# A change to a kernel

A Trainium2 kernel in raw Bass. Each change is traced through the code before it is run; then its result is given, and at the end why.

## The inputs

From the reference program:

~~~python
D_MODEL = 1024
BATCH = 1
SEQ = 512
DEPTH = 2
CHUNK = 64
NORM_EPS = 1e-6
FFN_HALF = 0.5
D_FF = 2816
A_HEAD_DIM = 64
A_WIDTH = D_MODEL // 2
A_HEADS = A_WIDTH // A_HEAD_DIM
W_LORA = 64
A_LORA = 64
G_LORA = 128
GN_EPS = 64e-5
A_PROJ = 3 * A_WIDTH + W_LORA + A_LORA + G_LORA
A_SPLITS = (A_WIDTH, 2 * A_WIDTH, 3 * A_WIDTH, 3 * A_WIDTH + W_LORA,
            3 * A_WIDTH + W_LORA + A_LORA)
B_WIDTH = D_MODEL // 2
B_BLOCKS = 8
B_BLOCK_DIM = B_WIDTH // B_BLOCKS
CONV_WIDTH = 4
LRU_C = 8.0
IN_PROJ = A_PROJ + 2 * B_WIDTH
C_HEAD_DIM = 64
C_HEADS = D_MODEL // C_HEAD_DIM
C_WIDTH = C_HEADS * C_HEAD_DIM
Q_BLOCK = 128
HEAD_DIM = 64
A_GROUPS = 4
A_WIDTH_2 = A_GROUPS * HEAD_DIM
A_CHUNK = 128
B_HEADS = 4
B_WIDTH_2 = B_HEADS * HEAD_DIM
RET_CHUNK = 128
ROPE_BASE = 10000.0
C_HEADS_2 = 8
C_KV_HEADS = 2
C_WIDTH_2 = C_HEADS_2 * HEAD_DIM
C_KV_WIDTH = C_KV_HEADS * HEAD_DIM
CMP_BLOCK = 32
CMP_STRIDE = 16
SEL_BLOCK = 64
N_SEL = 8
WINDOW = 512
CONV_WIDTH_2 = 3
def setup_inputs(seed=0):
    out = dict(first_inputs(seed))
    for name, value in second_inputs(seed + 1).items():
        if name != "x":
            out[name + "_2"] = value
    return out
def setup_inputs(seed=0):
    import zlib
    import numpy as np
    out = dict(_drawn_inputs(seed))
    spreads = {}
    factors = {'l0_k_k': 3.532, 'l0_gate_a_b': 8.0, 'l0_gate_x_b': 8.0}
    for name, (base, spread) in spreads.items():
        noise = np.random.default_rng([zlib.crc32(name.encode()), seed]).standard_normal(out[name].shape)
        drawn = base * np.exp(spread * noise) if base else spread * noise
        out[name] = __import__('jax').numpy.asarray(drawn.astype(out[name].dtype))
    for name, factor in factors.items():
        out[name] = (out[name] * factor).astype(out[name].dtype)
    return out
~~~

## The kernel

This version passes the check below. Parts that the changes do not touch are left out, as marked.

~~~python
import numpy as np
import concourse.bass as bass
from concourse import mybir
from contextlib import ExitStack
F32 = mybir.dt.float32
F32R = mybir.dt.float32r
ALU = mybir.AluOpType
ACT = mybir.ActivationFunctionType
AX = mybir.AxisListType.X
T = 512
D = 1024
DFF = 2816
NF = 22
CH = 8
NRAW = 4
NSPL = 4
ADA_EVERY = 3
N_ADA = 96
ALPHA = 4.0 ** 0.25
def param_columns():
    cols = []
# ... lines 22 to 31 left out
    at, out = 0, {}
# ... lines 33 to 36 left out
PC, NPC = param_columns()
# ... lines 38 to 46 left out
def constants():
# ... lines 48 to 82 left out
    at, where, arr = 0, {}, []
# ... lines 84 to 90 left out
FFN1, MIX0, FFN2, FFN3, MIX1, FFN4, HYB0, CONV0, HYB1, CONV1 = range(10)
NAMES = {FFN1: "l0_ffn1", FFN2: "l0_ffn2", FFN3: "l1_ffn1", FFN4: "l1_ffn2"}
# ... lines 93 to 99 stand in the diff
    def did(self, *events):
        self.count += 1
        for event in events:
            self.table[event] = (self.handle.name, self.count)
        return self.handle
# ... lines 105 to 107 left out
    def wait_ge(self, *events):
        for event in events:
            if not self.table:
                continue
            name, count = self.table[event]
            if self.passed.get(name, 0) < count:
                self.passed[name] = count
                self.engine.wait_ge(self.handles[name], count)
# ... lines 116 to 118 left out
        self.at, self.where, self.former = 0, {}, {}
# ... lines 120 to 131 left out
    def before(self, *name):
        return self.former[name]
# ... lines 134 to 139 left out
PROJ0 = [14, 15, 16, 17, 18, 19, 20, 21, 12, 13, 4, 5, 6, 7, 0, 1, 2, 3, 8, 9, 10, 11]
# ... lines 141 to 146 stand in the diff
def build(nc, a, order, known):
    ctx = ExitStack()
    with ctx:
# ... lines 150 to 157 left out
        def place(name, cols, dt=F32, at=None):
            if at is None:
                at = cur[0]
                cur[0] += -(-cols * 4 // 32) * 32
            return nc.alloc_sbuf_tensor_at(name, [128, cols], dt, offset=at), at
        X, _ = place("X", 8 * T)
        RAW, _ = place("RAW", NRAW * CH * 128)
        SPH, _ = place("SPH", NSPL * CH * 128, F32R)
        SPL, _ = place("SPL", NSPL * CH * 128, F32R)
        HH, h_at = place("HH", 8 * T, F32R)
        HL, _ = place("HL", 8 * T, F32R)
        Yh, _ = place("Yh", 8 * T, at=h_at)
        AH, a_at = place("AH", NF * T, F32R)
        AL, _ = place("AL", NF * T, F32R)
        WK, _ = place("WK", 2 * NF * T, at=a_at)
        SCR, _ = place("SCR", 5 * T)
        ACC, _ = place("ACC", T)
        RS, _ = place("RS", T)
        ADA, _ = place("ADA", 1024)
        PCT, _ = place("PCT", NPC)
# ... lines 178 to 183 stand in the diff
        SCRX = SML[:, 16:48]
        assert cur[0] <= nc.sbuf_usable_end, cur[0] - nc.sbuf_usable_end
        banks = [ctx.enter_context(nc.psum_tensor(f"ps{i}", [128, 512], F32)) for i in range(8)]
        pe_done, act_done = signal("s_tensor_done"), signal("s_scalar_done")
        dve_done, pool_done = signal("s_vector_done"), signal("s_gpsimd_done")
# ... lines 189 to 202 left out
        def hp(k, lo=0, hi=T):
            return HH[:, k * T + lo:k * T + hi], HL[:, k * T + lo:k * T + hi]
        def pc(name, i=0, n=1):
            return PCT[:, PC[name] + i:PC[name] + i + n]
        def xt(k):
            return X[:, k * T:(k + 1) * T]
# ... lines 209 to 214 left out
        def modc(l, o, k, n=1):
            return MOD[:, l * 48 + o * 8 + k:l * 48 + o * 8 + k + n]
        IDENT, MEANM, BD = CST[:, 0:128], CST[:, 128:256], CST[:, 256:384]
        ONE, EPS6, EPS5, EPSG = SML[:, 0:1], SML[:, 1:2], SML[:, 2:3], SML[:, 3:4]
        def item_of(n):
            return n + min(n // 2, N_ADA)
# ... lines 221 to 235 left out
        def hyb_places(s):
# ... lines 237 to 240 left out
            H.update(C1=C1, PERM=C1[:, 0:128], CAUS=C1[:, 128:256], COS=C1[:, 256:768], SIN=C1[:, 768:1280],
# ... lines 242 to 250 left out
                     PT=[WK[:, (29 + 3 * i) * T:(29 + 3 * i) * T + 1280] for i in range(2)],
# ... lines 252 to 257 stand in the diff
            return [("ysc", s - 1, 6), ("ysc", s - 1, 7)] if s else []
        def hyb_done(s):
            return [("nsl", s, 3)]
        ps = Ring([b for b in banks])
        scr = Ring([SCR[:, i * T:(i + 1) * T] for i in range(5)])
# ... lines 263 to 498 left out
        def tensor_program(e):
            w = Waits(e, handles, known)
            tile = [0]
            def begin_chunk(c):
# ... lines 503 to 509 stand in the diff
                    mm.then_inc(pe_done.did(("adamm", b)))
            def blocks(name, k0, c0, n=1):
                c, p = tile[0] // CH, tile[0] % CH
                if p == 0:
                    begin_chunk(c)
                for i in range(n):
                    order.append((name, k0, c0 + 128 * i))
                tile[0] += n
                o = (c % NSPL) * 1024 + p * 128
                used = [("used", c)] if tile[0] % CH == 0 else []
                return SPH[:, o:o + 128 * n], SPL[:, o:o + 128 * n], used
            def wmm(out, block, rhs, start, stop, *done):
                wh, wl, used = blocks(*block)
                e.matmul(out, wh, rhs[0], start=start, stop=False)
                e.matmul(out, wh, rhs[1], start=False, stop=False)
                mm = e.matmul(out, wl, rhs[0], start=False, stop=stop)
                if used or done:
# ... lines 527 to 538 stand in the diff
                    wmm(ps["proj", s, i][:], (wname, k * 128, c0), hp(k), k == 0, k == 7,
                        *([("proj", s, i)] if k == 7 else []))
            def project_tokens(s, grp, n, wname, c0):
                for c in range(4):
                    w.wait_ge(*ps.before("vp", s, grp, c))
                for k in range(8):
                    wh, wl, used = blocks(wname, k * 128, c0, 4)
                    for c in range(4):
                        hh, hl = hp(k, 128 * c, 128 * c + 128)
# ... lines 548 to 576 left out
            def ffn(s):
                n = NAMES[s]
                cols = [c0 + m * 128 for m in range(NF) for c0 in (0, DFF)]
# ... lines 580 to 585 left out
            def conv(s):
                l = (s - CONV0) // 2
                cols = [c0 + m * 128 for m in range(NF) for c0 in (0, DFF)]
# ... lines 589 to 594 left out
            def mix0(s):
                cols = [128 * m for m in PROJ0]
# ... lines 597 to 754 left out
            def mix1(s):
                cols = [128 * m for m in range(16)]
# ... lines 757 to 797 left out
                def values(h):
                    p0, at = 64 * (h % 2), stick["AT"][h % 2]
# ... lines 800 to 815 left out
            def hyb(s):
                l = (s - HYB0) // 2
                wn = f"w_in_2{l}"
                cols = [128 * m for m in range(16)]
# ... lines 820 to 963 left out
                ready = [("sgl", s, 0), ("sgl", s, 1), ("gnl", s, 0), ("gnl", s, 1)] + [("nsl", s, r) for r in range(4)]
# ... lines 965 to 967 left out
            stages = [ffn, mix0, ffn, ffn, mix1, ffn, hyb, conv, hyb, conv]
            for s in range(a["last"] + 1):
                stages[s](s)
        def scalar_program(e):
            w = Waits(e, handles, known)
            halved = [0]
            def halve_to(c):
                while halved[0] <= min(c, a["chunks"] - 1):
                    n = halved[0]
                    w.wait_ge(("raw", item_of(n)), *([("used", n - NSPL)] if n >= NSPL else []))
                    q, r = n % NSPL * 1024, item_of(n) % NRAW * 1024
                    e.activation(SPH[:, q:q + 1024], RAW[:, r:r + 1024], ACT.Copy).then_inc(hi_ready.did(("hi", n)))
                    halved[0] += 1
            def ln_exp_table():
                e.preload_act_table_set("natural_log_exp_and_others")
            def rsqrt_of(src, out, eps, scale, first, second):
                ln_exp_table()
                e.activation(out, src, ACT.Ln, bias=eps, scale=scale).then_inc(act_done.did(first))
                w.wait_ge(first)
                e.activation(out, out, ACT.Exp, scale=-0.5).then_inc(act_done.did(second))
            def rsqrt_of_x(s, *free):
                w.wait_ge(("xsum", s), *free)
# ... lines 990 to 996 stand in the diff
                        w.wait_ge(("out", s, 0), ("xsum", s), *([("rcolp",)] if s == MIX1 else []))
                        e.activation(ACC[:], ps["out", s, 0][:], ACT.Square).then_inc(act_done.did(("ysq", s, 0)))
                    else:
                        w.wait_ge(("out", s, m), *scr.before("yq", s, m))
                        e.activation(scr["yq", s, m], ps["out", s, m][:], ACT.Square).then_inc(
                            act_done.did(("ysq", s, m)))
            def rsqrt_of_y(s, *free):
                w.wait_ge(("ysum", s), *free)
                rsqrt_of(ps["ysum", s][:], RS[:], EPS6, 1.0, ("yln", s), ("yrs", s))
            def next_tile(s, k, free):
                if s > a["last"]:
                    return
                hi, lo = hp(k)
                if s in GAINS:
                    w.wait_ge(("x", s, k), free)
                    e.activation(hi, xt(k), ACT.Copy, scale=pc(GAINS[s], k)).then_inc(act_done.did(("hh", s, k)))
                    if k == 0:
                        w.wait_ge(*([("ysum", s - 1)] if s else []))
                        e.activation(ACC[:], xt(0), ACT.Square).then_inc(act_done.did(("xsq", s, 0)))
                    else:
                        w.wait_ge(*scr.before("xq", s, k))
                        e.activation(scr["xq", s, k], xt(k), ACT.Square).then_inc(act_done.did(("xsq", s, k)))
# ... lines 1019 to 1037 stand in the diff
                XB, GB = [14, 15, 16, 17], [18, 19, 20, 21]
                M2, Av, IU = [22, 23, 24, 25], [26, 27, 28, 29], [30, 31, 32, 33]
# ... lines 1040 to 1046 stand in the diff
                        for j in range(4):
# ... lines 1048 to 1065 left out
                    else:
                        w.wait_ge(("lam8",), ("iu", j), ("gta", j))
                        e.activation(wk(M2[j]), wk(Av[j]), ACT.Tanh, scale=s2[:, j:j + 1],
                                     bias=s2[:, j:j + 1]).then_inc(act_done.did(("gt2", j)))
                        e.activation(wk(Av[j]), wk(Av[j]), ACT.Exp, scale=s1[:, j:j + 1],
                                     bias=s1[:, j:j + 1]).then_inc(act_done.did(("a_", j)))
# ... lines 1072 to 1078 stand in the diff
                        e.activation(s2, s2, ACT.Exp).then_inc(act_done.did(("lam_exp",)))
                        w.wait_ge(("lam_exp",))
                        e.activation(s2, s2, ACT.Ln, bias=ONE).then_inc(act_done.did(("lam_ln",)))
                    if i >= 8:
                        m = PROJ0[i]
                        w.wait_ge(("pe0", i), ("om",), *ah_free(s))
                        e.activation(wk(unit[m]), scr["pc0", i], ACT.Copy, scale=om[:, m:m + 1]).then_inc(
# ... lines 1086 to 1164 left out
                for j, seg in skewed(4, 3):
# ... lines 1166 to 1169 left out
                    elif seg == 2:
                        w.wait_ge(("fvar", j))
                        rsqrt_of(ps["fvar", j][:], q, EPSG, 1.0 / 64, ("fln", j), ("frs", j))
                        w.wait_ge(("fo", j))
# ... lines 1174 to 1189 stand in the diff
                        w.wait_ge(("vp", s, half, c), ("rcol",), *ah_free(s))
                        e.activation(wk(16 + 2 * c, 2)[:, 512 * half:512 * half + 512], ps["vp", s, half, c][:], ACT.Copy,
                                     scale=rcol[:, c:c + 1]).then_inc(act_done.did(("v", half, c)))
# ... lines 1193 to 1228 left out
                def values(h):
                    if h % 2:
                        w.wait_ge(("val", h), ("vp", s, 1, 3))
                        e.activation(hp(h // 2)[0], ps["ob", h // 2][:], ACT.Copy).then_inc(
                            act_done.did(("ah1", h // 2)))
                scores(0)
                for h in range(16):
                    weights(h)
                    if h < 15:
                        scores(h + 1)
# ... lines 1239 to 1250 stand in the diff
                    e.activation(Y[:, m * T:(m + 1) * T], ps["out", s, m][:], ACT.Copy, scale=modc(l, o, m)).then_inc(
                        act_done.did(("y0", s, m)))
            def layer_norm(s, gname, bname, *free):
                Y = Yh if s in (CONV0, CONV1) else Ya
                for k in range(8):
                    w.wait_ge(("yc", s, k), *scr.before("yq", s, k))
                    e.activation(scr["yq", s, k], Y[:, k * T:(k + 1) * T], ACT.Square).then_inc(
                        act_done.did(("ysq", s, k, "made")))
# ... lines 1259 to 1273 stand in the diff
                        e.activation(g, ps["proj", s, i][:], ACT.Identity, scale=pc(cwn, 88 + mt),
# ... lines 1275 to 1280 left out
                scaled_out(s, l, 5, ("proj", s, 2 * NF - 1))
                layer_norm(s, f"ln2_g_2{l}", f"ln2_b_2{l}", *rs_free(s))
            def hyb(s):
                l = (s - HYB0) // 2
# ... lines 1285 to 1291 stand in the diff
                        e.activation(wk(i), ps["proj", s, i][:], f, scale=sc).then_inc(act_done.did(("pj", s, i)))
                for grp in range(2):
                    halve_to(BASE[s] + 16 + 4 * grp + 3 + AHEAD)
# ... lines 1295 to 1359 left out
                for n in range(16):
# ... lines 1361 to 1367 left out
                    if n % 4 == 3:
                        w.wait_ge(("sval", s, n))
                        e.activation(hp(4 + r)[0], ps["so", s, r][:], ACT.Copy).then_inc(act_done.did(("nsh", s, r)))
                scaled_out(s, l, 2, *hyb_done(s))
                layer_norm(s, f"ln1_g_2{l}", f"ln1_b_2{l}", *rs_free(s))
            w.wait_ge(("pc",), ("boot_pool",))
            cs = pc("c_2", 0, 8)
# ... lines 1375 to 1382 stand in the diff
                stages[s](s)
# ... lines 1384 to 1389 stand in the diff
                r = item_of_ada(i) % NRAW * 1024
# ... lines 1391 to 1407 stand in the diff
                    if n % 2 == 0 and 0 < n <= 2 * N_ADA:
                        ada(n // 2 - 1)
                    w.wait_ge(("hi", n))
                    q, r = n % NSPL * 1024, item_of(n) % NRAW * 1024
# ... lines 1412 to 1418 stand in the diff
                if s in GAINS:
                    w.wait_ge(("hh", s, k))
# ... lines 1421 to 1457 stand in the diff
                        dve_done.did(("gate", s, m)))
                    w.wait_ge(("proj", s, 2 * m + 1), *scr.before("u", s, m))
                    e.tensor_tensor(u, ps["proj", s, 2 * m + 1][:], RS[:], ALU.mult).then_inc(
# ... lines 1461 to 1467 left out
            def mix0(s):
# ... lines 1469 to 1507 left out
                def lru_iu(j):
                    xc = wk(IU[j])
                    w.wait_ge(("gtx", j), ("conv", j))
# ... lines 1511 to 1517 stand in the diff
                        e.tensor_tensor(wk((XB + GB)[i]), ps["proj", s, i][:], RS[:], ALU.mult).then_inc(
                            dve_done.did(("pe0", i)))
                    else:
                        c, u = scr["pc0", i], wk(unit[m])
                        w.wait_ge(("proj", s, i), *scr.before("pc0", i))
                        e.tensor_tensor(c, ps["proj", s, i][:], RS[:], ALU.mult).then_inc(dve_done.did(("pe0", i)))
# ... lines 1524 to 1625 left out
                        e.tensor_tensor(v4(MX["T", hf]), v4(ps["nt", c, hf][:]), bc4(IDENT), ALU.add).then_inc(
                            dve_done.did(("t", c, hf, 0)))
# ... lines 1628 to 1632 left out
                                e.tensor_tensor(MX["T", hf], MX["T", hf], ps["dt", c, hf, lv][:], ALU.add).then_inc(
                                    dve_done.did(("t", c, hf, lv)))
# ... lines 1635 to 1660 left out
                for j, seg in skewed(4, 3):
# ... lines 1662 to 1666 left out
                    elif seg == 2:
# ... lines 1668 to 1676 left out
                        hi, lo = hp(j)
                        w.wait_ge(("mh", j), ("fo", j))
                        e.tensor_tensor(lo, y, hi.bitcast(F32), ALU.subtract).then_inc(dve_done.did(("ml", j)))
                copies_of_out(s)
# ... lines 1681 to 1687 stand in the diff
                halve_to(BASE[s] + 23 + AHEAD)
# ... lines 1689 to 1727 left out
                postnorm(s, "l1_mix_post_g")
# ... lines 1729 to 1738 stand in the diff
                    y = Y[:, k * T:(k + 1) * T]
# ... lines 1740 to 1759 stand in the diff
                        e.scalar_tensor_tensor(g[:, 1:T], b[:, 0:T - 1], pc(cwn, 44 + mt), g[:, 1:T], ALU.mult,
# ... lines 1761 to 1770 left out
                layer_norm(s)
            def hyb(s):
                l = (s - HYB0) // 2
                H = hyb_places(s)
# ... lines 1775 to 1781 stand in the diff
                for grp in range(2):
                    halve_to(BASE[s] + 16 + 4 * grp + 3 + AHEAD)
# ... lines 1784 to 1802 left out
                def blocks(kv, src):
                    for hf in range(2):
                        pos = H["pos" + kv][:, 16 * hf:16 * hf + 16].rearrange("p (i o) -> p i o",
                                                                             o=1).broadcast_to([128, 16, 31])
                        x = wk(src)[:, 16 * hf:16 * hf + 496].rearrange("p (j i) -> p i j", i=16)
                        w.wait_ge(("sm2", s), *([("kcp", s)] if kv == "v" else []))
                        b = e.tensor_tensor(H["Gv"][:, 16 * hf:16 * hf + 16, :], x, pos, ALU.add)
                    b.then_inc(dve_done.did(("cblk", s, kv)))
# ... lines 1811 to 1960 left out
                layer_norm(s)
            def mods_ready():
# ... lines 1963 to 1968 stand in the diff
                g = pc(n + "_post_g", 0, 8)
                h = e.tensor_scalar(g, g, 0.5, None, ALU.mult)
# ... lines 1971 to 1982 stand in the diff
        def gpsimd_program(e):
            w = Waits(e, handles, known)
# ... lines 1985 to 2023 stand in the diff
                e.memset(RM, 1.0).then_inc(pool_done.did(("rm1",)))
                w.wait_ge(("rm1",))
                e.memset(RM.rearrange("p (c t) -> p c t", c=4)[:, :, 0:1], 0.0).then_inc(pool_done.did(("rm",)))
                w.wait_ge(("prep_dd",))
                e.memset(S, 0.0).then_inc(pool_done.did(("state", 0)))
# ... lines 2029 to 2050 left out
                    inverse(0, i)
# ... lines 2052 to 2058 stand in the diff
                    q = 256 if kt == 3 else 0
# ... lines 2060 to 2063 left out
                def end_tile(h, kt):
                    w.wait_ge(("zl", h, kt))
                    cut(zy(h, kt)).then_inc(pool_done.did(("zcut", h, kt)))
# ... lines 2067 to 2081 left out
                def weights(h):
                    for kt in range(3, -1, -1):
                        n, o = 512 - 128 * kt, off[kt]
                        w.wait_ge(("att", h, kt))
                        cut(stick["AT"][h % 2][:, o:o + n]).then_inc(pool_done.did(("cut", h, kt)))
                scores(0)
                for h in range(16):
# ... lines 2089 to 2095 stand in the diff
                e.memset(H["KC"], 0.0).then_inc(pool_done.did(("kc0", s)))
# ... lines 2097 to 2109 stand in the diff
            def load_to(j):
                while items[0] <= j:
                    i = items[0]
                    is_ada = i % 3 == 2 and i // 3 < N_ADA
                    n = i // 3 if is_ada else i - min((i + 1) // 3, N_ADA)
                    items[0] += 1
                    if not is_ada and n >= a["chunks"]:
                        continue
                    if i >= NRAW:
                        f = i - NRAW
                        if f % 3 == 2 and f // 3 < N_ADA:
                            w.wait_ge(("ada", f // 3))
                        else:
                            w.wait_ge(("lo", f - min((f + 1) // 3, N_ADA)))
                    r = i % NRAW
                    e.dma_start(RAW[:, r * 1024:(r + 1) * 1024], a["wa"][n] if is_ada else a["ws"][n]).then_inc(
                        landing(raw_landed[r], ("raw", i)), 16)
# ... lines 2127 to 2129 left out
            for k in range(8):
                e.dma_start(xt(k), a["x"][:, k * T:(k + 1) * T]).then_inc(landing(x_landed[k], ("x", 0, k)), 16)
# ... lines 2132 to 2134 left out
            for s in range(a["last"] + 1):
                if s == MIX0:
                    ahead(s)
                    w.wait_ge(*ah_free(s))
                    e.dma_start(wk(41, 3), a["sm1"]).then_inc(landing(table_landed, ("sm1",)), 16)
                    load_to(item_of(BASE[s] + 29 - 8) + NRAW)
                    w.wait_ge(("ml", 7), ("sm1",))
                    e.dma_start(rwkv["LV"], consts(["strict", "incl"] + [f"lv{i}" for i in range(7)])).then_inc(
                        landing(table_landed, ("lv",)), 16)
                elif s == MIX1:
# ... lines 2145 to 2206 left out
def small_arrays(inputs):
    pc = np.zeros((128, NPC), np.float32)
# ... lines 2209 to 2223 left out
    for l in range(2):
        def at(n):
# ... lines 2226 to 2261 left out
    pc, sm1, sm2 = small_arrays(inputs)
# ... lines 2263 to 2272 left out
~~~

## The check

Each version is built for the chip and then run in the instruction-level simulator with its race detector on. The run must end, and the outputs must be finite and agree with the reference within bounds. A version can fail by a data race, a semaphore race, a deadlock, NaN or inf, wrong values, a read of memory that it has not written, or a refusal by the build. The simulator fills memory that was never written with NaN and refuses most reads of bytes that still belong to an earlier tile.

## Change 1, to the kernel above

~~~diff
--- before.py
+++ after.py
@@ -93,7 +93,7 @@
 CHUNKS = [66, 30, 66, 66, 32, 66, 32, 66, 32, 66]
 BASE = [sum(CHUNKS[:s]) for s in range(10)]
 N_CHUNKS = sum(CHUNKS)
-AHEAD = 2
+AHEAD = 4
 class Signal:
     def __init__(self, handle, table):
         self.handle, self.table, self.count = handle, table, 0
@@ -141,6 +141,8 @@
 STEPS_INV, STEPS_CHUNK = 14, 7
 GAINS = {FFN1: "l0_ffn1_pre_g", MIX0: "l0_mix_pre_g", FFN2: "l0_ffn2_pre_g", FFN3: "l1_ffn1_pre_g",
          MIX1: "l1_mix_pre_g", FFN4: "l1_ffn2_pre_g"}
+LN_NEXT = {HYB0: ("ln1_g_20", "ln1_b_20", 0, 3), CONV0: ("ln2_g_20", "ln2_b_20", 1, 0),
+           HYB1: ("ln1_g_21", "ln1_b_21", 1, 3)}
 CHUNKS_OUT = [22, 8, 22, 22, 8, 22, 8, 22, 8, 22]
 HYB_STEPS = [("gn", 0), ("soft", 0, 0), ("cv", 0), ("gn", 1), ("soft", 1, 0), ("cv", 1), ("soft", 0, 1), ("cv", 2),
              ("gn", 2), ("cv", 3), ("soft", 1, 1)]
@@ -178,6 +180,7 @@
         CST, _ = place("CST", 3 * 128)
         MOD, _ = place("MOD", 96)
         SML, _ = place("SML", 48)
+        LNM, _ = place("LNM", 48)
         Ya, _ = place("Ya", 8 * T, at=a_at)
         YLa, _ = place("YLa", 4 * T, at=h_at)
         YLb, _ = place("YLb", 4 * T, at=h_at + 8 * T * 4)
@@ -252,6 +255,11 @@
                      ST=[wk(4)[:, 16 * i:16 * i + 16] for i in range(3)], CA=AH[:, 5 * T:5 * T + 128],
                      IR=AH[:, 5 * T + 128:5 * T + 256])
             return H
+        def ahead_of(s, i):
+            return BASE[s] + max(8, i + AHEAD)
+        boot_halves = [0, 0, 1, 2, 2, 3, 4, 5]
+        def ahead_of_out(s, m):
+            return BASE[s] + CHUNKS[s] - 1 + min(AHEAD + -((7 - m) * CHUNKS_OUT[s] // 8) - 1, AHEAD - 1)
         def ah_free(s):
             return [] if s == 0 else [("x", s, 7)] if s - 1 in (MIX0, MIX1, HYB0, HYB1) else [("out", s - 1, 7)]
         def rs_free(s):
@@ -503,7 +511,7 @@
                 w.wait_ge(("lo", c))
                 if c % 16 == 14 and c < 2 * N_ADA:
                     b = c // 16
-                    w.wait_ge(("ada", c // 2), *ps.before("adamm", b))
+                    w.wait_ge(("ada", 8 * b + 7), *ps.before("adamm", b))
                     for m in range(8):
                         mm = e.matmul(ps["adamm", b][:, m:m + 1], ADA[:, m * 128:(m + 1) * 128], ONE, start=True,
                                       stop=True)
@@ -527,12 +535,21 @@
                     mm.then_inc(pe_done.did(*used, *done))
             def project_first(s, wname, cols):
                 for k in range(8):
+                    hh, hl = hp(k)
+                    halves = []
+                    w.wait_ge(("hh", s, k))
                     for i in range(6):
                         if k == 0:
                             w.wait_ge(*ps.before("proj", s, i))
-                        w.wait_ge(("hl", s, k))
-                        wmm(ps["proj", s, i][:], (wname, k * 128, cols[i]), hp(k), k == 0, k == 7,
-                            *([("proj", s, i)] if k == 7 else []))
+                        wh, wl, used = blocks(wname, k * 128, cols[i])
+                        halves.append((wh, used))
+                        e.matmul(ps["proj", s, i][:], wh, hh, start=k == 0, stop=False)
+                        e.matmul(ps["proj", s, i][:], wl, hh, start=False, stop=False)
+                    w.wait_ge(("hl", s, k))
+                    for i, (wh, used) in enumerate(halves):
+                        mm = e.matmul(ps["proj", s, i][:], wh, hl, start=False, stop=k == 7)
+                        if used or k == 7:
+                            mm.then_inc(pe_done.did(*used, *([("proj", s, i)] if k == 7 else [])))
             def project(s, i, wname, c0):
                 w.wait_ge(*ps.before("proj", s, i))
                 for k in range(8):
@@ -990,7 +1007,7 @@
                 rsqrt_of(ps["xsum", s][:], RS[:], EPS6, 1.0, ("xln", s), ("rs", s))
             def squares_of_out(s):
                 for m in range(8):
-                    halve_to(BASE[s] + CHUNKS[s] - 1 + AHEAD - (7 - m) * CHUNKS_OUT[s] // 8)
+                    halve_to(ahead_of_out(s, m))
                     if m == 7:
                         ln_exp_table()
                     if m == 0:
@@ -1019,19 +1036,22 @@
                 else:
                     w.wait_ge(("hx", s, k), free)
                     e.activation(hi, scr["hx", s, k], ACT.Copy).then_inc(act_done.did(("hh", s, k)))
+            def next_tiles(s):
+                for k in range(8):
+                    next_tile(s, k, ("out", s - 1, 7))
+                    if k % 2:
+                        halve_to(BASE[s] + 3 + k // 2)
             def ffn(s):
-                halve_to(BASE[s] + 5 + AHEAD)
                 rsqrt_of_x(s, *rs_free(s))
                 for m in range(NF):
-                    halve_to(BASE[s] + max(5, 2 * m + 1) + AHEAD)
+                    halve_to(ahead_of(s, 2 * m + 1))
                     w.wait_ge(("gate", s, m))
                     e.activation(scr["g", s, m], scr["g", s, m], ACT.Silu).then_inc(act_done.did(("silu", s, m)))
                     w.wait_ge(("prod", s, m), *ah_free(s))
                     e.activation(ah(m), scr["g", s, m], ACT.Copy).then_inc(act_done.did(("ah", s, m)))
                 squares_of_out(s)
                 rsqrt_of_y(s, ("up", s, NF - 1))
-                for k in range(8):
-                    next_tile(s + 1, k, ("out", s, 7))
+                next_tiles(s + 1)
             def mix0(s):
                 om = SCRX
                 s1, s2 = om[:, 16:20], om[:, 20:24]
@@ -1040,7 +1060,6 @@
                 R, LO, GLO = [0, 1, 2, 3], 12, 13
                 unit = {12: 12, 13: 13, **{4 + j: 4 + j for j in range(4)}, **{j: j for j in range(4)},
                         **{8 + j: 8 + j for j in range(4)}}
-                halve_to(BASE[s] + 5 + AHEAD)
                 rsqrt_of_x(s, *rs_free(s))
                 def lru(j, seg):
                     if j == "scan":
@@ -1072,7 +1091,7 @@
                         w.wait_ge(("a_", j), *scr.before("gq", j))
                         e.activation(scr["gq", j], wk(Av[j]), ACT.Square).then_inc(act_done.did(("a2", j)))
                 for i in range(22):
-                    halve_to(BASE[s] + max(5, i) + AHEAD)
+                    halve_to(ahead_of(s, i))
                     if i == 7:
                         w.wait_ge(("lam_min",))
                         ln_exp_table()
@@ -1174,16 +1193,14 @@
                         e.activation(hp(j)[0], wk(R[j]), ACT.Copy).then_inc(act_done.did(("mh", j)))
                 squares_of_out(s)
                 rsqrt_of_y(s, ("pw0", 21))
-                for k in range(8):
-                    next_tile(s + 1, k, ("out", s, 7))
+                next_tiles(s + 1)
             def mix1(s):
-                halve_to(BASE[s] + 5 + AHEAD)
                 rsqrt_of_x(s, *rs_free(s))
                 w.wait_ge(("rcolp",))
                 rcol = SCRX[:, 0:4]
                 rsqrt_of(ps["rcolp",][:, 0:4], rcol, EPS6, 1.0, ("rcln",), ("rcol",))
                 for i in range(6, 16):
-                    halve_to(BASE[s] + i + AHEAD)
+                    halve_to(ahead_of(s, i))
                 for half in range(2):
                     halve_to(BASE[s] + 16 + 4 * half + 3 + AHEAD)
                     for c in range(4):
@@ -1239,12 +1256,11 @@
                     values(h)
                 squares_of_out(s)
                 rsqrt_of_y(s, ("qk", 15))
-                for k in range(8):
-                    next_tile(s + 1, k, ("out", s, 7))
+                next_tiles(s + 1)
             def scaled_out(s, l, o, *free):
                 Y = Yh if s in (CONV0, CONV1) else Ya
                 for m in range(8):
-                    halve_to(BASE[s] + CHUNKS[s] - 1 + AHEAD - (7 - m) * CHUNKS_OUT[s] // 8)
+                    halve_to(ahead_of_out(s, m))
                     if m == 7:
                         ln_exp_table()
                     w.wait_ge(("out", s, m), ("mods",), *free)
@@ -1259,15 +1275,17 @@
                 w.wait_ge(("yvar", s), *free)
                 rsqrt_of(ps["yvar", s][:], RS[:], EPS5, 1.0, ("yln", s), ("yrs", s))
                 for k in range(8):
+                    next_tile(s + 1, k, ("out", s, 7))
                     w.wait_ge(("ysc", s, k))
                     e.activation(xt(k), Y[:, k * T:(k + 1) * T], ACT.Identity, scale=pc(gname, k),
                                  bias=pc(bname, k)).then_inc(act_done.did(("x", s + 1, k)))
-                    next_tile(s + 1, k, ("out", s, 7))
+                    if k % 2 and s < a["last"]:
+                        halve_to(BASE[s + 1] + 3 + k // 2)
             def conv(s):
                 l = (s - CONV0) // 2
                 cwn, cbn = f"conv_w_2{l}", f"conv_b_2{l}"
                 for m in range(NF):
-                    halve_to(BASE[s] + max(5, 2 * m + 1) + AHEAD)
+                    halve_to(ahead_of(s, 2 * m + 1))
                     for i, mt, nm in ((2 * m, m, "g"), (2 * m + 1, NF + m, "u")):
                         g = scr[nm, s, m]
                         w.wait_ge(("proj", s, i), *scr.before(nm, s, m))
@@ -1285,7 +1303,7 @@
                 H = hyb_places(s)
                 U, QB, GB, QC = [0, 1], [2, 3], [6, 7], [8, 9, 10, 11]
                 for i in range(16):
-                    halve_to(BASE[s] + max(5, i) + AHEAD)
+                    halve_to(ahead_of(s, i))
                     if i in U or i in GB or i in QC:
                         f, sc = (ACT.Gelu_apprx_tanh, 1.0) if i in U else (ACT.Silu, 1.0) if i in GB else (ACT.Copy, 0.125)
                         w.wait_ge(("proj", s, i), *ah_free(s))
@@ -1375,8 +1393,7 @@
             e.activation(cs, cs, ACT.Silu).then_inc(act_done.did(("cond",)))
             for k in range(8):
                 next_tile(FFN1, k, ("boot_pool",))
-                if k in (0, 3):
-                    halve_to(k // 3)
+                halve_to(boot_halves[k])
             w.wait_ge(("cst",))
             stages = [ffn, mix0, ffn, ffn, mix1, ffn, hyb, conv, hyb, conv]
             for s in range(a["last"] + 1):
@@ -1384,6 +1401,11 @@
         def vector_program(e):
             w = Waits(e, handles, known)
             halved = [0]
+            def mods(b):
+                l, o = b // 6, b % 6
+                w.wait_ge(("adamm", b))
+                e.tensor_tensor(MOD[:, b * 8:b * 8 + 8], ps["adamm", b][:, 0:8], pc(f"b_ada_2{l}", 8 * o, 8),
+                                ALU.add).then_inc(dve_done.did(("mod", b)))
             def ada(i):
                 b, k = i // 8, i % 8
                 c = pc("c_2", k)
@@ -1391,17 +1413,14 @@
                 raw = RAW[:, r:r + 1024]
                 w.wait_ge(("raw", item_of_ada(i)))
                 if k == 0:
-                    w.wait_ge(("cond",), *([("adamm", b - 1)] if b else []))
+                    if b:
+                        mods(b - 1)
+                    w.wait_ge(("cond",))
                     e.tensor_scalar(ADA[:], raw, c, None, ALU.mult).then_inc(dve_done.did(("ada", i)))
                 else:
                     w.wait_ge(("ada", i - 1))
                     e.scalar_tensor_tensor(ADA[:], raw, c, ADA[:], ALU.mult, ALU.add).then_inc(
                         dve_done.did(("ada", i)))
-                if k == 7:
-                    l, o = b // 6, b % 6
-                    w.wait_ge(("adamm", b))
-                    e.tensor_tensor(MOD[:, b * 8:b * 8 + 8], ps["adamm", b][:, 0:8], pc(f"b_ada_2{l}", 8 * o, 8),
-                                    ALU.add).then_inc(dve_done.did(("mod", b)))
             def halve_to(c):
                 while halved[0] <= min(c, a["chunks"] - 1):
                     n = halved[0]
@@ -1412,7 +1431,11 @@
                     e.tensor_tensor(SPL[:, q:q + 1024], RAW[:, r:r + 1024], SPH[:, q:q + 1024].bitcast(F32),
                                     ALU.subtract).then_inc(lo_ready.did(("lo", n)))
                     halved[0] += 1
-            def next_tile(s, k):
+            def add_square(s, k):
+                if s <= a["last"] and s in GAINS and k:
+                    w.wait_ge(("xsq", s, k), *([("xacc", s, k - 1)] if k > 1 else []))
+                    e.tensor_tensor(ACC[:], ACC[:], scr["xq", s, k], ALU.add).then_inc(dve_done.did(("xacc", s, k)))
+            def next_tile(s, k, after_hx=None):
                 if s > a["last"]:
                     return
                 hi, lo = hp(k)
@@ -1421,37 +1444,52 @@
                     e.scalar_tensor_tensor(lo, xt(k), pc(GAINS[s], k), hi.bitcast(F32), ALU.mult,
                                            ALU.subtract).then_inc(dve_done.did(("hl", s, k)))
                 else:
-                    l, o = (s - HYB0) // 2, 0 if s in (HYB0, HYB1) else 3
                     t = scr["hx", s, k]
-                    w.wait_ge(("x", s, k), ("mods",), *scr.before("hx", s, k))
-                    e.tensor_scalar(t, xt(k), modc(l, o + 1, k), modc(l, o, k), ALU.mult, ALU.add).then_inc(
-                        dve_done.did(("hx", s, k)))
+                    if s == HYB0:
+                        w.wait_ge(("x", s, k), ("mods",), *scr.before("hx", s, k))
+                        x, g, b = xt(k), modc(0, 1, k), modc(0, 0, k)
+                    else:
+                        at = 16 * (s - 1 - HYB0)
+                        w.wait_ge(("ysc", s - 1, k), ("mods",), *scr.before("hx", s, k))
+                        x = (Yh if s == HYB1 else Ya)[:, k * T:(k + 1) * T]
+                        g, b = LNM[:, at + k:at + k + 1], LNM[:, at + 8 + k:at + 9 + k]
+                    e.tensor_scalar(t, x, g, b, ALU.mult, ALU.add).then_inc(dve_done.did(("hx", s, k)))
+                    if after_hx:
+                        after_hx()
                     w.wait_ge(("hh", s, k))
                     e.tensor_tensor(lo, t, hi.bitcast(F32), ALU.subtract).then_inc(dve_done.did(("hl", s, k)))
             def copies_of_out(s, *free):
                 Y = Yh if s in NAMES else Ya
                 for m in range(8):
-                    halve_to(BASE[s] + CHUNKS[s] - 1 + AHEAD - (7 - m) * CHUNKS_OUT[s] // 8)
+                    halve_to(ahead_of_out(s, m))
                     w.wait_ge(("ysq", s, m), *free)
+                    if 0 < m < 7:
+                        w.wait_ge(*([("yacc", s, m - 1)] if m > 1 else []))
+                        e.tensor_tensor(ACC[:], ACC[:], scr["yq", s, m], ALU.add).then_inc(
+                            dve_done.did(("yacc", s, m)))
                     e.tensor_copy(Y[:, m * T:(m + 1) * T], ps["out", s, m][:]).then_inc(dve_done.did(("y", s, m)))
             def postnorm(s, gname):
                 Y = Yh if s in NAMES else Ya
                 def scale(k):
-                    if k % 2 == 0:
-                        y = Y[:, k * T:(k + 1) * T]
-                        w.wait_ge(("yrs", s), ("y", s, k))
-                        e.tensor_tensor(y, y, RS[:], ALU.mult).then_inc(dve_done.did(("ysc", s, k)))
+                    y = Y[:, k * T:(k + 1) * T]
+                    w.wait_ge(("yrs", s), ("y", s, k))
+                    e.tensor_tensor(y, y, RS[:], ALU.mult).then_inc(dve_done.did(("ysc", s, k)))
                 scale(0)
                 for k in range(8):
                     w.wait_ge(("ysc", s, k))
                     e.scalar_tensor_tensor(xt(k), Y[:, k * T:(k + 1) * T], pc(gname, k), xt(k), ALU.mult,
                                            ALU.add).then_inc(dve_done.did(("x", s + 1, k)))
-                    if k + 2 < 8:
-                        scale(k + 2)
+                    if k < 7:
+                        scale(k + 1)
+                    if k:
+                        add_square(s + 1, k - 1)
                     next_tile(s + 1, k)
+                    if k % 2 and s < a["last"]:
+                        halve_to(BASE[s + 1] + 3 + k // 2)
+                add_square(s + 1, 7)
             def ffn(s):
                 for m in range(NF):
-                    halve_to(BASE[s] + max(5, 2 * m + 1) + AHEAD)
+                    halve_to(ahead_of(s, 2 * m + 1))
                     g, u = scr["g", s, m], scr["u", s, m]
                     w.wait_ge(("proj", s, 2 * m), ("rs", s), *scr.before("g", s, m))
                     e.tensor_tensor(g, ps["proj", s, 2 * m][:], RS[:], ALU.mult).then_inc(
@@ -1511,7 +1549,7 @@
                     e.scalar_tensor_tensor(xc, wk(M2[j]), 1.0, xc, ALU.add, ALU.mult).then_inc(
                         dve_done.did(("iu", j)))
                 for i in range(22):
-                    halve_to(BASE[s] + max(5, i) + AHEAD)
+                    halve_to(ahead_of(s, i))
                     m = PROJ0[i]
                     if i < 8:
                         w.wait_ge(("proj", s, i), ("rs", s), *ah_free(s))
@@ -1681,7 +1719,7 @@
                 postnorm(s, "l0_mix_post_g")
             def mix1(s):
                 for i in range(16):
-                    halve_to(BASE[s] + max(5, i) + AHEAD)
+                    halve_to(ahead_of(s, i))
                     w.wait_ge(("proj", s, i), ("rs", s), *ah_free(s))
                     e.scalar_tensor_tensor(wk(i), ps["proj", s, i][:], 0.125 if i < 8 else 1.0, RS[:], ALU.mult,
                                            ALU.mult).then_inc(dve_done.did(("qk", i)))
@@ -1729,10 +1767,17 @@
             def residual_out(s):
                 Y = Yh if s in (CONV0, CONV1) else Ya
                 for m in range(8):
-                    halve_to(BASE[s] + CHUNKS[s] - 1 + AHEAD - (7 - m) * CHUNKS_OUT[s] // 8)
+                    halve_to(ahead_of_out(s, m))
                     y = Y[:, m * T:(m + 1) * T]
                     w.wait_ge(("y0", s, m))
                     e.scalar_tensor_tensor(y, xt(m), ALPHA, y, ALU.mult, ALU.add).then_inc(dve_done.did(("y", s, m)))
+                    w.wait_ge(("y", s, m))
+                    if m == 0:
+                        w.wait_ge(("ysum", s - 1), *([("xsum", s - 1)] if s - 1 in GAINS else []))
+                        e.tensor_copy(ACC[:], y).then_inc(dve_done.did(("yacc", s, 0)))
+                    elif m < 7:
+                        w.wait_ge(("yacc", s, m - 1))
+                        e.tensor_tensor(ACC[:], ACC[:], y, ALU.add).then_inc(dve_done.did(("yacc", s, m)))
             def layer_norm(s):
                 Y = Yh if s in (CONV0, CONV1) else Ya
                 for k in range(8):
@@ -1740,20 +1785,23 @@
                     w.wait_ge(("ysum", s), ("y", s, k), *([("yacc", s, k)] if k < 7 else []))
                     e.tensor_tensor(y, y, ps["ysum", s][:], ALU.subtract).then_inc(dve_done.did(("yc", s, k)))
                 def scale(k):
-                    if k % 2 == 0:
+                    if k < 8:
                         y = Y[:, k * T:(k + 1) * T]
                         w.wait_ge(("yrs", s), ("ysq", s, k, "made"))
                         e.tensor_tensor(y, y, RS[:], ALU.mult).then_inc(dve_done.did(("ysc", s, k)))
                 scale(0)
                 for k in range(8):
-                    if k + 2 < 8:
-                        scale(k + 2)
-                    next_tile(s + 1, k)
+                    if s == a["last"]:
+                        scale(k + 1)
+                        continue
+                    next_tile(s + 1, k, lambda: scale(k + 1))
+                    if k % 2:
+                        halve_to(BASE[s + 1] + 3 + k // 2)
             def conv(s):
                 l = (s - CONV0) // 2
                 cwn = f"conv_w_2{l}"
                 for m in range(NF):
-                    halve_to(BASE[s] + max(5, 2 * m + 1) + AHEAD)
+                    halve_to(ahead_of(s, 2 * m + 1))
                     for i, mt, nm in ((2 * m, m, "g"), (2 * m + 1, NF + m, "u")):
                         g, b = scr[nm, s, m], ps["proj", s, i]
                         w.wait_ge(("c0", s, i))
@@ -1775,7 +1823,7 @@
                 U, QB, KB, GB, QC = [0, 1], [2, 3], [4, 5], [6, 7], [8, 9, 10, 11]
                 VAB, VSW, VA, M, VV = H["VAB"], H["VSW"], H["VA"], H["M"], H["VV"]
                 for i in range(16):
-                    halve_to(BASE[s] + max(5, i) + AHEAD)
+                    halve_to(ahead_of(s, i))
                     if i in (2, 3, 4, 5, 12, 13, 14, 15):
                         w.wait_ge(("proj", s, i), *ah_free(s))
                         e.tensor_copy(wk(i), ps["proj", s, i][:]).then_inc(dve_done.did(("pj", s, i)))
@@ -1963,6 +2011,17 @@
                 for l in range(2):
                     for o in (1, 4):
                         m = e.tensor_scalar(modc(l, o, 0, 8), modc(l, o, 0, 8), 1.0, None, ALU.add)
+                m.then_inc(dve_done.did(("mods0",)))
+                w.wait_ge(("mods0",))
+                for s, (g, b, l, o) in LN_NEXT.items():
+                    at = 16 * (s - HYB0)
+                    m = e.tensor_tensor(LNM[:, at:at + 8], pc(g, 0, 8), modc(l, o + 1, 0, 8), ALU.mult)
+                    n = e.tensor_tensor(LNM[:, at + 8:at + 16], pc(b, 0, 8), modc(l, o + 1, 0, 8), ALU.mult)
+                n.then_inc(dve_done.did(("lnm0",)))
+                w.wait_ge(("lnm0",))
+                for s, (g, b, l, o) in LN_NEXT.items():
+                    at = 16 * (s - HYB0) + 8
+                    m = e.tensor_tensor(LNM[:, at:at + 8], LNM[:, at:at + 8], modc(l, o, 0, 8), ALU.add)
                 m.then_inc(dve_done.did(("mods",)))
             w.wait_ge(("pc",), ("boot_pool",))
             for n in NAMES.values():
@@ -1971,12 +2030,15 @@
             h.then_inc(dve_done.did(("halved_g",)))
             for k in range(8):
                 next_tile(FFN1, k)
-                if k in (0, 3):
-                    halve_to(k // 3)
+                if k > 1:
+                    add_square(FFN1, k - 1)
+                halve_to(boot_halves[k])
+            add_square(FFN1, 7)
             w.wait_ge(("cst",), ("halved_g",))
             stages = [ffn, mix0, ffn, ffn, mix1, ffn, hyb, conv, hyb, conv]
             for s in range(a["last"] + 1):
                 if s == FFN4:
+                    mods(11)
                     w.wait_ge(("mod", 11))
                     mods_ready()
                 stages[s](s)
@@ -1985,39 +2047,6 @@
             for i, v in enumerate((1.0, 1e-6, 1e-5, 64e-5)):
                 m = e.memset(SML[:, i:i + 1], v)
             m.then_inc(pool_done.did(("boot_pool",)))
-            def squares_of_x(s):
-                if s > a["last"] or s not in GAINS:
-                    return
-                for k in range(1, 8):
-                    w.wait_ge(("xsq", s, k), *([("xacc", s, k - 1)] if k > 1 else []))
-                    e.tensor_tensor(ACC[:], ACC[:], scr["xq", s, k], ALU.add).then_inc(pool_done.did(("xacc", s, k)))
-            def odd_scales(s, ready):
-                Y = Yh if s in NAMES or s in (CONV0, CONV1) else Ya
-                for k in (1, 3, 5, 7):
-                    y = Y[:, k * T:(k + 1) * T]
-                    w.wait_ge(("yrs", s), ready(k))
-                    e.tensor_tensor(y, y, RS[:], ALU.mult).then_inc(pool_done.did(("ysc", s, k)))
-                    if s + 1 <= a["last"] and s + 1 in GAINS:
-                        for k in ((1, 2) if k == 5 else (3, 4, 5, 6, 7) if k == 7 else ()):
-                            w.wait_ge(("xsq", s + 1, k), *([("xacc", s + 1, k - 1)] if k > 1 else []))
-                            e.tensor_tensor(ACC[:], ACC[:], scr["xq", s + 1, k], ALU.add).then_inc(
-                                pool_done.did(("xacc", s + 1, k)))
-            def postnorm(s):
-                for m in range(1, 7):
-                    w.wait_ge(("ysq", s, m), *([("yacc", s, m - 1)] if m > 1 else []))
-                    e.tensor_tensor(ACC[:], ACC[:], scr["yq", s, m], ALU.add).then_inc(pool_done.did(("yacc", s, m)))
-                odd_scales(s, lambda k: ("y", s, k))
-            def layer_norm(s):
-                Y = Yh if s in (CONV0, CONV1) else Ya
-                for m in range(7):
-                    y = Y[:, m * T:(m + 1) * T]
-                    if m == 0:
-                        w.wait_ge(("y", s, m), ("ysum", s - 1), *([("xsum", s - 1)] if s - 1 in GAINS else []))
-                        e.tensor_copy(ACC[:], y).then_inc(pool_done.did(("yacc", s, 0)))
-                    else:
-                        w.wait_ge(("y", s, m), ("yacc", s, m - 1))
-                        e.tensor_tensor(ACC[:], ACC[:], y, ALU.add).then_inc(pool_done.did(("yacc", s, m)))
-                odd_scales(s, lambda k: ("ysq", s, k, "made"))
             def mix0(s):
                 RM, S, MX, LV = rwkv["RM"], rwkv["S"], rwkv["MX"], rwkv["LV"]
                 w.wait_ge(("proj", s, 21))
@@ -2052,7 +2081,6 @@
                 for c in range(3):
                     for i in range(STEPS_INV):
                         inverse(c + 1, i)
-                postnorm(s)
             def mix1(s):
                 off = [0, 512, 896, 1152]
                 def zy(h, kt):
@@ -2089,7 +2117,6 @@
                     weights(h)
                     if h < 15:
                         scores(h + 1)
-                postnorm(s)
             def hyb(s):
                 H = hyb_places(s)
                 w.wait_ge(*ah_free(s))
@@ -2097,13 +2124,10 @@
                 w.wait_ge(("sm2", s))
                 e.affine_select(out=H["wsv"], in_=H["wsv"], pattern=[[0, 4], [1, 128]], compare_op=ALU.is_ge, fill=0.0,
                                 base=0, channel_multiplier=-1).then_inc(pool_done.did(("wsm", s)))
-                layer_norm(s)
-            w.wait_ge(("pc",))
-            squares_of_x(FFN1)
             w.wait_ge(("cst",))
-            stages = [postnorm, mix0, postnorm, postnorm, mix1, postnorm, hyb, layer_norm, hyb, layer_norm]
-            for s in range(a["last"] + 1):
-                stages[s](s)
+            for s, stage in ((MIX0, mix0), (MIX1, mix1), (HYB0, hyb), (HYB1, hyb)):
+                if s <= a["last"]:
+                    stage(s)
         def sync_program(e):
             w = Waits(e, handles, known)
             items = [0]
~~~

### Trace

1. Hunks in order.
- `AHEAD` 2→4. It enters every `halve_to` target; SPH/SPL have `NSPL=4` slots and RAW has `NRAW=4`.
- `LN_NEXT`, and the SBUF tile `LNM` (48 fp32, 192 B).
- Helpers `ahead_of`, `boot_halves`, `ahead_of_out`.
- Tensor: the `adamm` wait is renamed. `project_first` splits hh and hl matmuls.
- Scalar: `halve_to(BASE+5+AHEAD)` is removed before `rsqrt_of_x`. `next_tiles` halves at odd k. `layer_norm` calls `next_tile` earlier.
- Vector: `mods(b)` is deferred to the next block. `add_square`, the `yacc` sums and all `ysc` scales move here. `hx` comes from `ysc` and LNM, except in HYB0.
- `mods_ready` builds LNM. `mods(11)` runs before FFN4.
- Gpsimd: sums and odd scales are removed. Of the stages, only mix0, mix1 and hyb remain.
- Sync: no line altered.

2. `adamm` wait. It runs only when `c % 16 == 14`, so c=16b+14 and c//2=8b+7. The name is the same event.

3. `project_first`. Tile 7 is k=1, i=1 and ends chunk 0. Its `used` travels in `halves` and is incremented on its hl matmul. Does any later matmul still read chunk 0? Tile 6 (k=1, i=0) has its hl matmul just before, and the wl reads come earlier. The Trainium skill's TensorE page says MATMULs complete in program order, so the increment covers them. Each bank gets `start` at k=0 with hh, and `stop` at k=7 with hl. Sound.

4. Does the held `used` starve the halving? Halving chunk n waits for `("used", n-4)`. In `next_tiles`, k=1,3,5,7 reach BASE+3..BASE+6, which need used BASE-1, BASE+0, BASE+1, BASE+2. Chunk 2 ends at tile 23, which is k=3, i=5; its hh and hl were queued before k=7. At boot, k=6 and k=7 reach chunks 4 and 5 and need used 0 and 1, ending in k=1 and k=2. No cycle.

5. `rsqrt_of_x` now waits for `xsum` with BASE+6 halved (5 at boot). `project_first` takes 48 tiles, chunks 0..5. Where the `xsum` matmul stands relative to project 6 is left out, so this stays undecided.

6. `ahead_of(s, i)` needs used BASE+i before proj i is drained. That is proj i's own last tile, and its bank was freed about eight allocations before. For i=0 the target BASE+8 needs used BASE+4, inside `project_first`. The split slots alone do not block.

7. `ahead_of_out`, ffn: m=0 gives 65+4-19-1=49, needing used 45. If the outputs come one after another, out 0 ends at tile 21, in chunk 46. m=7 gives 68, needing used 64. Mix0: m=0 gives BASE+25, needing used 21. The split-slot side holds.

8. Do the raw loads also reach the new targets? `halve_to` on scalar waits `("raw", item_of(n))`. Sync is a single in-order queue with table waits between loads, and it is unchanged. In MIX0 it runs `load_to(item_of(BASE[s] + 29 - 8) + NRAW)` and then `w.wait_ge(("ml", 7), ("sm1",))`.
BASE[MIX0]=66, and 66+21=87. `item_of(87)`=87+43=130, so with NRAW the limit is 134.
Item 134: 134%3==2, so it is ada item 44. Item 133 is chunk 133-44=89=BASE+23. Chunk 90 has item 90+45=135, above the limit. So until `("ml", 7)` fires, chunk BASE+24 is not loaded by this call.

9. Could `ahead(s)`, whose body is left out, have loaded farther? It runs before the `sm1` DMA. Loading item 135 waits for the release of item 131, ada 43, since 131%3==2 and 131//3=43. The vector engine issues ada(43) only in halving chunk 88 (n//2-1=43), which is BASE+22. In the old loop that was reached at i=20, past the `lam8` preparation that appears at i=7. If that preparation reads the `sm1` parameters, as its place suggests, a longer `ahead` would already have locked the passing kernel.

10. Old targets in mix0's loop: i=20 gave BASE+22 and i=21 gave BASE+23, exactly the last chunk loaded. New targets: i=19 gives BASE+23, i=20 gives BASE+24 (chunk 90), i=21 gives BASE+25. At i=20 scalar waits for raw item 135 inside `halve_to(ahead_of(s, i))`, before its copy of `scr["pc0", i]`. Vector waits there too, on `("hi", 90)`.

11. Can `("ml", 7)` come without scalar and vector passing i=20? The printed sibling is `hi, lo = hp(j)`, `w.wait_ge(("mh", j), ("fo", j))`, `tensor_tensor(lo, ...)` with event `("ml", j)`; `mh` writes `hp(j)[0]` on scalar. If j=7 keeps that form, it overwrites HH/HL slot 7. `project` for i=20 and i=21 reads `hp(7)` as its k=7 moving operand, so `mh`/`ml` 7 must follow proj 21. The line emitting it is left out. Placing it ahead of trip 20 on both engines would require waiting for proj 21 in trip 19 or earlier, which the loop's form does not suggest. The cycle is then: sync waits ml 7; ml 7 sits behind vector's trip 20; vector waits hi 90; scalar waits raw 135; raw 135 sits behind sync's wait.

12. Remaining places. `mods(b-1)` at ada(8b), halving chunk 16b+2, waits for `adamm` issued at chunk 16b-2; `hi(16b+2)` already needs used 16b-2. ADA is rewritten only after that wait. `mods(11)` is called once before FFN4; 12 blocks give no b=12 trip.

13. LNM. `mods0` orders the +1 before the products, and `lnm0` orders the products before the add. The `mods` event follows the last add on the in-order vector engine. Readers wait `("mods",)`. HYB0 at=0, CONV0 at=16, HYB1 at=32; the reader's `16*(s-1-HYB0)` matches. Algebra: (y·g+b)·(1+sc)+sh equals y·(g·(1+sc)) + (b·(1+sc)+sh). Values agree.

14. `layer_norm` on vector: `hx` k reads Y k after `ysc` k, then scale(k+1) runs through the lambda before the hh wait. Scalar's `next_tile(k)` needs only hx k, and x k needs ysc k. No inversion. HYB1 takes Yh in HH/HL space: hh k overwrites bytes of Yh that scalar's later x read may need, and the same region was used before. `("out", s, 7)` does not protect Yh, because `Yh` is at `h_at` over HH.
For s=CONV0, `next_tile(HYB1, k)` on scalar writes `hp(k)[0]` = HH slot k, the bytes of Yh tile k, and now precedes `e.activation(xt(k), Y[k], Identity)`. That would overwrite Y before x is formed, and the order within scalar's queue does not save it. This is a second fault, of wrong values, reached only in CONV0.

15. Ranking. Step 14's overwrite occurs in stage 7. The MIX0 load cycle occurs in stage 1, or is found when the run stalls, on every schedule. The forecast is a deadlock in MIX0: the halving lead grew to 4 while sync's literal load limit stayed at BASE+23. The unseen `ml` 7 line is the remaining doubt for the kind of failure.

Verdict before the run: it deadlocks (chance of passing: 4 in 100).

### Result

The version deadlocked.

~~~text
DeadlockException: Deadlock detected!
simulate(): machine quiescent with 20 timeline(s) still parked — deadlock:
  core 0 I-17850: parked on SemWait { wait: SyncWait { sync_type: semaphore, id: 104, ant_name: Some("s_weight_hi_ready"), wait_mode: sem_ge_imm, wait_value: Some(91), wait_reg: None }, receive_overhead_ns: 7 }
  core 0 I-23240: parked on SemWait { wait: SyncWait { sync_type: semaphore, id: 109, ant_name: Some("s_raw3_landed"), wait_mode: sem_ge_imm, wait_value: Some(544), wait_reg: None }, receive_overhead_ns: 4 }
  core 0 I-2425: parked on SemWait { wait: SyncWait { sync_type: semaphore, id: 101, ant_name: Some("s_scalar_done"), wait_mode: sem_ge_imm, wait_value: Some(144), wait_reg: None }, receive_overhead_ns: 12 }
[cut]
~~~

## Trying a fix

Steps 8 to 11 hold: s_weight_hi_ready at 91 means chunk 90, and s_raw3_landed at 544 means 34 landings, so item 135. The sync limit must reach item 136, for BASE+25. The patch also mends step 14's overwrite and the `mods(11)` call step 12 accepted. The message is cut.

~~~diff
--- before.py
+++ after.py
@@ -1276,8 +1276,11 @@
                 rsqrt_of(ps["yvar", s][:], RS[:], EPS5, 1.0, ("yln", s), ("yrs", s))
                 for k in range(8):
-                    next_tile(s + 1, k, ("out", s, 7))
+                    if s != CONV0:
+                        next_tile(s + 1, k, ("out", s, 7))
                     w.wait_ge(("ysc", s, k))
                     e.activation(xt(k), Y[:, k * T:(k + 1) * T], ACT.Identity, scale=pc(gname, k),
                                  bias=pc(bname, k)).then_inc(act_done.did(("x", s + 1, k)))
+                    if s == CONV0:
+                        next_tile(s + 1, k, ("out", s, 7))
                     if k % 2 and s < a["last"]:
                         halve_to(BASE[s + 1] + 3 + k // 2)
@@ -1427,4 +1430,6 @@
                     if n % 2 == 0 and 0 < n <= 2 * N_ADA:
                         ada(n // 2 - 1)
+                    if n == 2 * N_ADA + 2:
+                        mods(N_ADA // 8 - 1)
                     w.wait_ge(("hi", n))
                     q, r = n % NSPL * 1024, item_of(n) % NRAW * 1024
@@ -2039,5 +2044,4 @@
             for s in range(a["last"] + 1):
                 if s == FFN4:
-                    mods(11)
                     w.wait_ge(("mod", 11))
                     mods_ready()
@@ -2162,5 +2166,5 @@
                     w.wait_ge(*ah_free(s))
                     e.dma_start(wk(41, 3), a["sm1"]).then_inc(landing(table_landed, ("sm1",)), 16)
-                    load_to(item_of(BASE[s] + 29 - 8) + NRAW)
+                    load_to(item_of(BASE[s] + 21 + AHEAD))
                     w.wait_ge(("ml", 7), ("sm1",))
                     e.dma_start(rwkv["LV"], consts(["strict", "incl"] + [f"lv{i}" for i in range(7)])).then_inc(
~~~

Item 136 waits only for chunk 88's release, so both last trips of MIX0 can halve. `mods(11)` before FFN4 likely held a PSUM bank that FFN3 needs; at chunk 194 it waits for a matmul issued at chunk 190, already required. In CONV0, x now reads Yh before hh overwrites it. The risk is left-out sync limits in MIX1 and the hybrids, which may still suit the smaller lead, and left-out ring orders. Chance of passing: 66 in 100.

The patched version failed with a data race.

~~~text
RaceCondition: Single-core race (core 0)
WRITE(HH_53) without proper synchronization with prior op READ(Yh_55) which is Activation instruction #1511, but this WRITE is only synchronized with Activation instructions through #1510.
Prior Instruction I-26086 : ACT Activation wait:S[s_vector_done]>=1721 out=[dt.float32@X_49_set:[[4096, 128], [1, 512]]] in=[dt.float32@Yh_55_set:[[4096, 128], [1, 512]], dt.float32@PCT_63_set+254:[[698, 128], [1, 1]], dt.float32@PCT_63_set+246:[[698, 128], [1, 1]], 0] func=ActivationFunctionType.Identity  update:S[s_scalar_done]++1
Current Instruction I-26088 : ACT Activation wait:S[s_vector_done]>=1722 out=[dt.float32r@HH_53_set:[[4096, 128], [1, 512]]] in=[dt.float32@SCR_59_set+1536:[[2560, 128], [1, 512]], 0, 1, 0] func=ActivationFunctionType.Copy  update:S[s_scalar_done]++1
~~~

### A second try, on top of the first

The first try's deadlock is gone; the run now reaches the hand-over from CONV0 to HYB1, where its patch fell short. The message names two scalar instructions: I-26086, Activation #1511, reads Yh with func Identity and writes X, and I-26088 writes HH with func Copy while ordered only through #1510. Yh stands at `h_at`, over HH, so tile k is the same bytes. Placing x before `next_tile` left only queue order between them: the copy waits for hx, and hx now follows ysc instead of x, so the old transitive ordering is gone. The argument `("out", s, 7)` covers nothing here. The repair supplies a wait for the Identity's own completion, `("x", s + 1, k)`; passing it as `free` puts it directly before the write.

~~~diff
--- before.py
+++ after.py
@@ -1282,5 +1282,5 @@
                                  bias=pc(bname, k)).then_inc(act_done.did(("x", s + 1, k)))
                     if s == CONV0:
-                        next_tile(s + 1, k, ("out", s, 7))
+                        next_tile(s + 1, k, ("x", s + 1, k))
                     if k % 2 and s < a["last"]:
                         halve_to(BASE[s + 1] + 3 + k // 2)
~~~

The x event is the increment of the Identity that reads Yh, already issued on the same queue and waiting only for ysc, so the added wait closes the race without a cycle. Scalar already waited for out 7 in `scaled_out`, so dropping it loses nothing. HYB0 and HYB1 use Ya, away from HH. A hidden fault could remain in HYB1 or CONV1, whose later parts are partly left out. Chance of passing: 85 in 100.

The patched version passed the check.

The run confirms that the patched version ends with right values and no race; it was not run on a chip. The patch cures the load cycle and the overwrite in CONV0. In CONV0 it gives up the early `next_tile`, so hh follows x. Loads past item 136 still wait for `("ml", 7)`. No run tested the `mods(11)` hunk alone, and its need was guessed from left-out ring lines. The first try's sentence that x reads Yh before hh overwrites it rested on queue order alone; the added wait is what the race detector accepts as that order.

## Why change 1 failed

The rule comes from the code: where the loading queue next waits for an event made after a loop, its loads before that wait have to cover the farthest chunk that the loop asks for. With `AHEAD = 2` that loop ended at BASE+23, exactly the last loaded chunk. A chip would hang too, since these are semaphore waits that the program itself can never meet.

The second rule comes from the first try's run: where two tensors stand over the same bytes, an engine's write of one has to be ordered by waits, direct or through other instructions, or by an explicit drain, after an earlier read of the other. There the race detector did not accept the order of scalar's own queue.

The trace in hindsight. The forecast was right. Steps 8 and 10 decided it, and their 134, 135, 89 and 90 recount correctly. Step 1 is false in one point, that `AHEAD` enters every `halve_to` target: `boot_halves` and the `BASE[s] + 3 + k // 2` targets leave `AHEAD` out; the forecast does not rest on this. Step 11 rested on the left-out `("ml", 7)` line and step 9 on the left-out `ahead`; the stall on item 135 settles that neither line loaded or released enough.

Step 14's second fault was never run as the change wrote it, because the deadlock came first. The first try put x before hh and met a race on those same bytes; the patched version adds the wait and passes.

Step 12 passed over a likely third fault. `adamm` 11 is issued at chunk 190, but `mods(11)` stood before FFN4 (BASE 260), so reuse of its bank in the 8-bank ring may wait for ever. The patched version calls it at n=194. The ring's release lines are left out, and no run had the old place past MIX0.

To carry over. When a lookahead constant grows, recompute every literal load limit on the issuing queue against the new farthest chunk. Do this first where that queue next waits for an event made after the loop it feeds. When a reader is moved to an earlier event, look for tensors over the same bytes that its old wait had kept in order.
